# A change to a kernel

A Trainium2 kernel in Tile. Each change is traced through the code before it is run; then its result is given, and at the end why.

## The inputs

From the reference program:

~~~python
D_MODEL = 2048
BATCH = 1
SEQ = 256
DEPTH = 2
GRID_W = 64
CTX_LEN = 256
N_MIXERS = 3
EXPAND = 2
D_BRANCH = EXPAND * D_MODEL
FNET_GROUPS = 16
FNET_GROUP_DIM = D_BRANCH // FNET_GROUPS
ATTN_HEAD_DIM = 64
ATTN_Q_HEADS = D_BRANCH // ATTN_HEAD_DIM
ATTN_KV_HEADS = 8
ATTN_GROUP = ATTN_Q_HEADS // ATTN_KV_HEADS
WINDOW = 128
ATTN_BLOCK = 128
ROPE_BASE = 10000.0
GMLP_CHUNK = 128
GMLP_GROUPS = 16
GMLP_GROUP_DIM = D_BRANCH // GMLP_GROUPS
EPS = 1e-6
NEG_INF = -1e30
kernel_name = 'hybrid_fnet_swa_gmlp_prefix_dit'
_drawn_inputs = setup_inputs
def setup_inputs(seed: int = 0) -> dict:
    key = jax.random.key(seed)
    ks = jax.random.split(key, 18)
    n_of = [len(range(m, DEPTH, N_MIXERS)) for m in range(N_MIXERS)]
    kvw2 = 2 * ATTN_KV_HEADS * ATTN_HEAD_DIM
    def nrm(k, shape, s):
        return jax.random.normal(k, shape, jnp.float32) * s
    return {
        'x': nrm(ks[0], (BATCH, SEQ, D_MODEL), 1.0),
        'c': nrm(ks[1], (BATCH, D_MODEL), 1.0),
        'ctx': nrm(ks[2], (BATCH, CTX_LEN, D_MODEL), 1.0),
        'c_ctx': nrm(ks[3], (D_MODEL,), 1.0),
        'norm_g': 1.0 + nrm(ks[4], (DEPTH, D_MODEL), 0.02),
        'ada_w': nrm(ks[5], (DEPTH, D_MODEL, 3 * D_MODEL), 0.5 * D_MODEL ** -0.5),
        'ada_b': nrm(ks[6], (DEPTH, 3 * D_MODEL), 0.02),
        'w_out': nrm(ks[7], (DEPTH, D_BRANCH, D_MODEL), D_BRANCH ** -0.5),
        'fnet_w_in': nrm(ks[8], (n_of[0], D_MODEL, 2 * D_BRANCH), D_MODEL ** -0.5),
        'fnet_w_mix': nrm(ks[9], (n_of[0], FNET_GROUPS, FNET_GROUP_DIM, FNET_GROUP_DIM), FNET_GROUP_DIM ** -0.5),
        'attn_w_in': nrm(ks[10], (n_of[1], D_MODEL, 2 * D_BRANCH + kvw2), D_MODEL ** -0.5),
        'attn_sink': nrm(ks[11], (n_of[1], ATTN_Q_HEADS), 0.5),
        'gmlp_w_in': nrm(ks[12], (n_of[2], D_MODEL, 3 * D_BRANCH), D_MODEL ** -0.5),
        'gmlp_w_s': nrm(ks[13], (n_of[2], GMLP_GROUPS, GMLP_CHUNK, GMLP_CHUNK), GMLP_CHUNK ** -0.5),
        'gmlp_b_s': 1.0 + nrm(ks[14], (n_of[2], GMLP_GROUPS, GMLP_CHUNK), 0.02),
        'gmlp_ln_g': 1.0 + nrm(ks[15], (n_of[2], D_BRANCH), 0.02),
        'gmlp_ln_b': nrm(ks[16], (n_of[2], D_BRANCH), 0.02),
        'final_g': 1.0 + nrm(ks[17], (D_MODEL,), 0.02),
    }
def setup_inputs(seed=0):
    import zlib
    import numpy as np
    out = dict(_drawn_inputs(seed))
    spreads = {}
    factors = {'ctx': 4.084, 'norm_g': 8.0, 'ada_b': 4.499, 'attn_sink': 8.0, 'final_g': 2.823}
    for name, (base, spread) in spreads.items():
        noise = np.random.default_rng([zlib.crc32(name.encode()), seed]).standard_normal(out[name].shape)
        drawn = base * np.exp(spread * noise) if base else spread * noise
        out[name] = __import__('jax').numpy.asarray(drawn.astype(out[name].dtype))
    for name, factor in factors.items():
        out[name] = (out[name] * factor).astype(out[name].dtype)
    return out
~~~

## The kernel

This version passes the check below. Parts that the changes do not touch are left out, as marked.

~~~python
from contextlib import ExitStack, nullcontext
import numpy as np
import concourse.bass as bass
import concourse.tile as tile
from concourse import mybir
from concourse._compat import with_exitstack
from concourse.masks import make_identity
F32 = mybir.dt.float32
F32R = mybir.dt.float32r
AF = mybir.ActivationFunctionType
ALU = mybir.AluOpType
AX = mybir.AxisListType
P = 128
D = 2048
KT = D // P
DB = 4096
NB = DB // P
N = 256
G = 16
GD = 256
NE = 6
EPS = 1e-6
@with_exitstack
def tile_dit(ctx: ExitStack, tc: tile.TileContext, a: dict, out: bass.AP):
    nc = tc.nc
    V, S, PE, GP = nc.vector, nc.scalar, nc.tensor, nc.gpsimd
    const = ctx.enter_context(tc.tile_pool(name="const", bufs=1))
    rawp = ctx.enter_context(tc.tile_pool(name="raw", bufs=3))
    wsp = ctx.enter_context(tc.tile_pool(name="ws", bufs=6))
    actp = ctx.enter_context(tc.tile_pool(name="act", bufs=34))
    pp = ctx.enter_context(tc.tile_pool(name="ps", bufs=8, space=bass.MemoryType.PSUM))
    dram = ctx.enter_context(tc.tile_pool(name="dram", bufs=1, space=bass.MemoryType.DRAM))
    def psum():
        return pp.tile([P, 512], F32, tag="ps", name="ps")
    def raw(src, q=None):
        t = rawp.tile([P, D], F32, tag="raw", name="raw")
        n = src.shape[-1]
        last_dma[0] = (q or nc.sync).dma_start(t[:, :n], src).ins
        return t
    last_dma = [None]
    def act(dt=F32):
        return actp.tile([P, 512], dt, tag="act", name="act")
    def cload(name, shape, q=None, pool=const):
        t = pool.tile(shape, F32, tag=name, name=name)
        (q or nc.gpsimd).dma_start(t, a[name])
        return t
    def split(h, l, src):
        S.copy(h, src)
        V.tensor_tensor(l, src, h.bitcast(F32), op=ALU.subtract)
    def half_split(t, i):
        h = wsp.tile([P, 1024], F32R, tag="ws", name="wh")
        l = wsp.tile([P, 1024], F32R, tag="ws", name="wl")
        split(h, l, t[:, i * 1024 : (i + 1) * 1024])
        return h, l
    def ws_split(t):
        return [half_split(t, i) for i in range(2)]
    def mm3(o, wh, wl, xh, xl, start, stop):
        PE.matmul(o, wh, xh, start=start, stop=False)
        PE.matmul(o, wh, xl, start=False, stop=False)
        PE.matmul(o, wl, xh, start=False, stop=stop)
    def rsqrt(pool, src, w, tag):
        v = pool.tile([P, w], F32, tag=tag + "v", name=tag + "v")
        t = pool.tile([P, w], F32, tag=tag + "s", name=tag + "s")
        r = pool.tile([P, w], F32, tag=tag + "r", name=tag + "r")
        V.tensor_scalar(v, src, 1.0 / D, EPS, op0=ALU.mult, op1=ALU.add)
        GP.tensor_tensor(r, v, mhalf[:, 0:w], op=ALU.pow)
        V.tensor_tensor(t, r, r, op=ALU.mult)
        V.scalar_tensor_tensor(t, t, -0.5, v, op0=ALU.mult, op1=ALU.mult)
        V.scalar_tensor_tensor(r, t, 1.5, r, op0=ALU.add, op1=ALU.mult)
        return r
    ident = const.tile([P, P], F32, name="ident")
    make_identity(nc, ident)
    ones = const.tile([P, 1], F32, name="ones")
    GP.memset(ones, 1.0)
    mhalf = const.tile([P, 4], F32, name="mhalf")
    GP.memset(mhalf, -0.5)
    def bcast_rows(r4, dst):
        o = psum()
        for t in range(4):
            PE.matmul(o[:, t * P : (t + 1) * P], r4[:, t : t + 1].broadcast_to([P, P]), ident, start=True, stop=True)
        S.copy(dst, o)
    gs0 = const.tile([P, KT, 2], F32, name="gs0")
    sh0 = const.tile([P, KT, 2], F32, name="sh0")
    gt0 = const.tile([P, KT, 2], F32, name="gt0")
    gs1 = const.tile([P, KT, 2], F32, name="gs1")
    sh1 = const.tile([P, KT, 2], F32, name="sh1")
    gt1 = const.tile([P, KT, 1], F32, name="gt1")
    cc = cload("cc", [P, KT, 2], nc.sync)
    adab = cload("adab", [P, 2, 3, KT, 2], nc.scalar)
    ng = cload("ng", [P, 2, KT, 2], nc.scalar)
    S.activation(cc, cc, AF.Silu)
    c32 = const.tile([P, KT, 32], F32, name="c32")
    GP.memset(c32, 0.0)
    V.tensor_copy(c32[:, :, 0:2], cc)
    sel = const.tile([P, 2], F32, name="sel")
    V.tensor_reduce(sel, ident.rearrange("p (c s) -> p s c", s=32)[:, 0:2, :], axis=AX.X, op=ALU.add)
    def load_uh(g, kh, ld=raw):
        v = ld(a["wu"][g, kh])[:, : 8 * 2 * 127].rearrange("p (k s c) -> p k s c", k=8, s=2)
        m = wsp.tile([P, 8, 127], F32, tag="ws", name="wm")
        GP.tensor_tensor(m, v[:, :, 0, :], v[:, :, 1, :], op=ALU.subtract)
        V.tensor_tensor(v[:, :, 0, :], v[:, :, 0, :], v[:, :, 1, :], op=ALU.add)
        return v[:, :, 0, :], m
    def split_uh(v, m, nms=("m", "p")):
        fl = {}
        for nm, t in [(nm, {"m": m, "p": v}[nm]) for nm in nms]:
            l = wfp.tile([P, 8, 127], F32R, tag="wf", name=f"w{nm}l")
            h = wfp.tile([P, 8, 127], F32R, tag="wf", name=f"w{nm}h")
            split(h, l, t)
            fl[nm] = (h, l)
        return fl
    def load_u(g):
        return [split_uh(*f) for f in [load_uh(g, kh) for kh in range(2)]]
    lay0 = ctx.enter_context(ExitStack())
    adap = lay0.enter_context(tc.tile_pool(name="ada", bufs=1))
    r_bc = adap.tile([P, 512], F32, name="r_bc")
    hx = []
    rawx = [[None, None] for _ in range(8)]
    us = ctx.enter_context(ExitStack())
    sta = ctx.enter_context(ExitStack())
    sx = sta.enter_context(tc.tile_pool(name="sx", reuse_waits="tile", bufs=1))
    zd = [dram.tile([P, 512], F32, name=f"zd{b}") for b in range(NE)]
    wu0 = []
    with tc.tile_pool(name="st", reuse_waits="tile", bufs=1, side="right") as st:
        xn = [[act() for _ in range(4)] for _ in range(4)]
        dm = sx.tile([P, 2, N], F32, name="dm")
        for s in range(2):
            for c in range(4):
                for t in (2 * s, 2 * s + 1):
                    nc.sync.dma_start(xn[t][c], a["x2"][t * P : (t + 1) * P, c * 512 : (c + 1) * 512])
            if s == 0:
                nc.sync.dma_start(dm, a["dmat"])
        ss = st.tile([P, 4, 4], F32, name="ss")
        rr = st.tile([P, 4], F32, name="rr")
        f0 = st.tile([P, KT, 2], F32, name="f0")
        sh16 = st.tile([P, KT, 2], F32, name="sh16")
        cnt = [0]
        def raw_st(src, nb=0):
            cnt[0] += 1
            if cnt[0] % 5 < 3:
                t = rawp.tile([P, D], F32, tag="raw", name="raw")
            else:
                t = st.tile([P, D], F32, tag="raw2", name="raw2", bufs=2)
            if nb:
                nc.sync.dma_start(t[:, : nb * 512].rearrange("p (b c) -> p b c", b=nb), src)
            else:
                nc.sync.dma_start(t[:, : src.shape[-1]], src)
            return t
        def ext(dt=F32):
            return st.tile([P, 512], dt, tag="ext", name="ext", bufs=16)
        dd = []
        rend = [None]
        def norm(s):
            for c in range(4):
                t = 2 * s
                dump = wsp.tile([P, 512], F32, tag="ws", name="dump")
                S.activation(dump, xn[t][c], AF.Square, accum_out=ss[:, t, c : c + 1])
                dump = wsp.tile([P, 512], F32, tag="ws", name="dump")
                V.tensor_tensor_reduce(dump, xn[t + 1][c], xn[t + 1][c], 1.0, 0.0, ALU.mult, ALU.add, ss[:, t + 1, c : c + 1])
            q = slice(2 * s, 2 * s + 2)
            s2 = st.tile([P, 2], F32, name=f"s2{s}")
            with tc.issue_after(rend[0]) if s else nullcontext():
                V.tensor_reduce(s2, ss[:, q, :], axis=AX.X, op=ALU.add)
            r = rsqrt(st, s2, 2, f"r{s}")
            dh = sx.tile([P, 2, N], F32R, name=f"dh{s}")
            dl = sx.tile([P, 2, N], F32R, name=f"dl{s}")
            for tt in range(2):
                S.activation(dh[:, tt], dm[:, tt], AF.Copy, scale=r[:, tt : tt + 1])
                V.scalar_tensor_tensor(dl[:, tt], dm[:, tt], r[:, tt : tt + 1], dh[:, tt].bitcast(F32), op0=ALU.mult, op1=ALU.subtract)
            rend[0] = V.tensor_copy(rr[:, q], r).ins
            dd.append((dh, dl))
        def xsplit(s, c):
            xh = sx.tile([P, 2, 512], F32R, tag="xh", name="xh", bufs=2)
            xl = sx.tile([P, 2, 512], F32R, tag="xl", name="xl", bufs=2)
            for tt in range(2):
                split(xh[:, tt], xl[:, tt], xn[2 * s + tt][c])
            return xh, xl
        def dft(s, c, xs):
            xh, xl = xs
            dh, dl = dd[s]
            for kp in (2 * c, 2 * c + 1):
                o = psum()
                for kk in range(2):
                    for tt in range(2):
                        q = slice((kp % 2) * N + kk * P, (kp % 2) * N + (kk + 1) * P)
                        mm3(o[:, kk * N : (kk + 1) * N], xh[:, tt, q], xl[:, tt, q], dh[:, tt, :], dl[:, tt, :], tt == 0, tt == 1)
                rawx[kp][s] = act()
                S.copy(rawx[kp][s], o)
        xT = [[None, None] for _ in range(8)]
        def turn_x(s, c):
            for kp in (2 * c, 2 * c + 1):
                o = psum()
                for kk in range(2):
                    for tt in range(2):
                        q = slice((kp % 2) * N + kk * P, (kp % 2) * N + (kk + 1) * P)
                        PE.transpose(o[:, kk * N + tt * P : kk * N + (tt + 1) * P], xn[2 * s + tt][c][:, q], ident)
                xT[kp][s] = act()
                if s == 0 and kp % 2:
                    S.copy(xT[kp][s], o)
                else:
                    V.tensor_copy(xT[kp][s], o)
        oa = {}
        def ada(i, which, kg):
            if kg == 0:
                oa[which] = psum()
            t = raw_st(a["awp"][which, i, kg])
            for j in range(4):
                PE.matmul(oa[which][j * 32 : (j + 1) * 32, :], c32[:, kg * 4 + j, :], t[:, j * 512 : (j + 1) * 512], start=kg == 0, stop=kg == 3)
        def rows_of(which):
            rows = st.tile([P, 512], F32, tag="rows", name="rows")
            S.copy(rows, oa.pop(which))
            return rows
        def turn(i, which, rows):
            o2 = psum()
            for j in range(4):
                PE.transpose(o2[:, j * P : (j + 1) * P], rows[:, j * P : (j + 1) * P], ident)
            kq = slice(i * 4, i * 4 + 4)
            dst = gs0 if which else sh0
            mod = st.tile([P, 4, 2], F32, tag="mod", name="mod")
            V.tensor_reduce(mod, o2.rearrange("p (j r c) -> p j c r", j=4, r=4)[:, :, 0:2, :], axis=AX.X, op=ALU.add)
            V.tensor_tensor(dst[:, kq], mod, adab[:, 0, which, kq], op=ALU.add)
            if which:
                V.scalar_tensor_tensor(dst[:, kq], dst[:, kq], 1.0, ng[:, 0, kq], op0=ALU.add, op1=ALU.mult)
            else:
                V.tensor_scalar(sh16[:, kq], dst[:, kq], 16.0, None, op0=ALU.mult)
        zo, zw = [], {}
        def z_load(i):
            wa = raw_st(a["wz0"][i])
            wb = raw_st(a["wz"][0 : NE - 4, :, i * 512 : (i + 1) * 512].rearrange("b p c -> p b c"), NE - 4)
            return wa, wb
        def z_w(i, wa, wb):
            pa = [half_split(wa, j) for j in range(2)]
            pb = []
            for b in range(NE - 4):
                h, l = ext(F32R), ext(F32R)
                split(h, l, wb[:, b * 512 : (b + 1) * 512])
                pb.append((h, l))
            for j in range(4):
                zw[4 * i + j] = [
                    *(tuple(t[:, (j % 2) * 512 + b * P : (j % 2) * 512 + (b + 1) * P] for t in pa[j // 2]) for b in range(4)),
                    *(tuple(t[:, j * P : (j + 1) * P] for t in p) for p in pb),
                ]
        zx = {}
        zl_end = [None]
        def z_x(k):
            h, l = ext(F32R), ext(F32R)
            for s in range(2):
                q = slice(s * N, (s + 1) * N)
                t = xT[k // 2][s][:, (k % 2) * N : (k % 2 + 1) * N]
                V.scalar_tensor_tensor(t, t, gs0[:, k, s : s + 1], r_bc[:, q], op0=ALU.mult, op1=ALU.mult)
                S.activation(h[:, q], t, AF.Identity, bias=sh0[:, k, s : s + 1])
                zl_end[0] = V.scalar_tensor_tensor(l[:, q], t, sh0[:, k, s : s + 1], h[:, q].bitcast(F32), op0=ALU.add, op1=ALU.subtract).ins
            zx[k] = (h, l)
        def z_step(k, bs=range(NE)):
            if not zo:
                zo.extend(psum() for _ in range(NE))
            for b in bs:
                mm3(zo[b], *zw[k][b], *zx[k], k == 0, k == KT - 1)
            if NE - 1 in bs:
                zx.pop(k)
        def hx_prep(k):
            i, kk = k // 2, k % 2
            h, l = act(F32R), act(F32R)
            for s in range(2):
                q = slice(s * N, (s + 1) * N)
                rw = rawx[i][s][:, kk * N : (kk + 1) * N]
                S.activation(h[:, q], rw, AF.Copy, scale=gs0[:, k, s : s + 1])
                V.scalar_tensor_tensor(l[:, q], rw, gs0[:, k, s : s + 1], h[:, q].bitcast(F32), op0=ALU.mult, op1=ALU.subtract)
                V.scalar_tensor_tensor(f0[:, k, s : s + 1], rw[:, 0:1], gs0[:, k, s : s + 1], sh16[:, k, s : s + 1], op0=ALU.mult, op1=ALU.add)
            h, l = (x.rearrange("p (s j) -> p s j", s=2) for x in (h, l))
            V.tensor_copy(h[:, :, 0], f0[:, k, :])
            V.tensor_tensor(l[:, :, 0], f0[:, k, :], h[:, :, 0].bitcast(F32), op=ALU.subtract)
            hx.append((h, l))
        early, late = range(NE // 2), range(NE // 2, NE)
        for c in range(4):
            turn_x(0, c)
        norm(0)
        xs = xsplit(0, 0)
        dft(0, 0, xs)
        xs = xsplit(0, 1)
        dft(0, 1, xs)
        ada(0, 1, 0)
        norm(1)
        xs = xsplit(0, 2)
        dft(0, 2, xs)
        ada(0, 1, 1)
        xs = xsplit(0, 3)
        dft(0, 3, xs)
        for c in range(4):
            turn_x(1, c)
        bcast_rows(rr, r_bc)
        ada(0, 1, 2)
        dft(1, 0, xsplit(1, 0))
        ada(0, 1, 3)
        rows = rows_of(1)
        dft(1, 1, xsplit(1, 1))
        turn(0, 1, rows)
        wr = z_load(0)
        ada(0, 0, 0)
        dft(1, 2, xsplit(1, 2))
        ada(0, 0, 1)
        dft(1, 3, xsplit(1, 3))
        sta.close()
        wfp = us.enter_context(tc.tile_pool(name="wfp", reuse_waits="tile", bufs=8))
        z_w(0, *wr)
        ada(0, 0, 2)
        ada(0, 0, 3)
        turn(0, 0, rows_of(0))
        for i in range(4):
            k = 4 * i
            for j in range(4):
                z_x(k + j)
                if j == 0:
                    with tc.issue_after(zl_end[0]):
                        hx_prep(k)
            if i < 3:
                ada(i + 1, 1, 0)
                ada(i + 1, 1, 1)
            z_step(k)
            hx_prep(k + 1)
            if i < 3:
                ada(i + 1, 1, 2)
                ada(i + 1, 1, 3)
                rows = rows_of(1)
            z_step(k + 1)
            if i < 3:
                turn(i + 1, 1, rows)
                wr = z_load(i + 1)
                ada(i + 1, 0, 0)
                ada(i + 1, 0, 1)
            else:
                wur = [load_uh(0, kh, raw_st) for kh in range(2)]
            hx_prep(k + 2)
            z_step(k + 2)
            if i < 3:
                z_w(i + 1, *wr)
                ada(i + 1, 0, 2)
                ada(i + 1, 0, 3)
                rows = rows_of(0)
            else:
                wu0.extend(split_uh(*w) for w in wur)
            hx_prep(k + 3)
            z_step(k + 3, early)
            if i < 3:
                turn(i + 1, 0, rows)
            z_step(k + 3, late)
        for b in range(NE):
            z = ext()
            S.activation(z, zo[b], AF.Silu)
            nc.gpsimd.dma_start(zd[b], z)
    ua = us.enter_context(tc.tile_pool(name="ua", reuse_waits="tile", bufs=2))
    cst = ua.tile([P, 4, P], F32, name="cst", bufs=1)
    nc.scalar.dma_start(cst, a["cst"])
    ch = ua.tile([P, 4, P], F32R, name="ch", bufs=1)
    cl = ua.tile([P, 4, P], F32R, name="cl", bufs=1)
    split(ch, cl, cst)
    mk = cload("mk", [96, G], nc.scalar, adap)
    wsr = wsp.tile([P, 512], F32, tag="ws", name="wsr")
    nc.scalar.dma_start(wsr, a["wsp"])
    sph, spl = act(F32R), act(F32R)
    split(sph, spl, wsr)
    def load_m(g):
        m = ua.tile([P, 2, GD], F32, tag="m", name="m", bufs=1)
        nc.scalar.dma_start(m, a["wm"][g])
        mt = wsp.tile([P, 2, GD], F32, tag="ws", name="mt")
        lr = ua.tile([P, 2, GD], F32R, tag="ml", name="ml")
        mh = ua.tile([P, 2, GD], F32R, tag="mh", name="mh")
        V.tensor_tensor(mt[:, 0], m[:, 0], m[:, 1], op=ALU.add)
        V.tensor_tensor(mt[:, 1], m[:, 0], m[:, 1], op=ALU.subtract)
        split(mh, lr, mt)
        o = psum()
        mm3(o[:, 0:GD], ch[:, 0, :], cl[:, 0, :], mh[:, 0, :], lr[:, 0, :], True, False)
        PE.matmul(o[:, 0:GD], ch[:, 2, :], mh[:, 1, :], start=False, stop=False)
        PE.matmul(o[:, 0:GD], ch[:, 2, :], lr[:, 1, :], start=False, stop=True)
        mm3(o[:, GD : 2 * GD], ch[:, 1, :], cl[:, 1, :], mh[:, 1, :], lr[:, 1, :], True, True)
        o2 = psum()
        PE.matmul(o2[0:96, 0:GD], ch[:, 3, 0:96], mh[:, 0, :], start=True, stop=False)
        PE.matmul(o2[0:96, 0:GD], ch[:, 3, 0:96], lr[:, 0, :], start=False, stop=True)
        pqh = ua.tile([P, 512], F32R, tag="pqh", name="pqh")
        pql = ua.tile([P, 512], F32R, tag="pql", name="pql")
        split(pqh, pql, o)
        sp = ua.tile([96, GD], F32R, tag="sp", name="sp")
        S.activation(sp, o2[0:96, 0:GD], AF.Copy, scale=mk[:, g : g + 1])
        V.scalar_tensor_tensor(sp[64:96, :], o2[64:96, 0:GD], mk[64:96, g : g + 1], sp[64:96, :].bitcast(F32), op0=ALU.mult, op1=ALU.subtract)
        return pqh, pql, sp
    parts = (("m", 128, 256), ("p", 0, 130))
    fd = [dram.tile([P, 512], F32, name=f"fd{b}") for b in range(NB)]
    up = us.enter_context(tc.tile_pool(name="up", reuse_waits="tile", bufs=2))
    asp = up.tile([96, 2, 130], F32R, name="asp", bufs=1)
    for g in range(G):
        w = load_u(g) if g else wu0
        if g == 0:
            am = []
            for i in range(2):
                mh = up.tile([P, 2, P], F32R, name=f"mh{i}", bufs=1)
                ml = up.tile([P, 2, P], F32R, name=f"ml{i}", bufs=1)
                for z in (mh, ml):
                    for s in range(2):
                        S.activation(z[:, s], ident, AF.Copy, scale=0.0)
                am.append((mh, ml))
        if g:
            pqh, pql, sp = load_m(g)
        oa = {}
        def part(xs, ks=range(KT)):
            for nm, c0, c1 in xs:
                if nm not in oa:
                    oa[nm] = psum()[0:127, 0 : 2 * (c1 - c0)].rearrange("p (s j) -> p s j", s=2)
            for k in ks:
                for nm, c0, c1 in xs:
                    wh, wl = w[k // 8][nm]
                    h, l = hx[k]
                    mm3(oa[nm], wh[:, k % 8, :], wl[:, k % 8, :], h[:, :, c0:c1], l[:, :, c0:c1], k == 0, k == KT - 1)
        if g < G - 1:
            part(parts[:1])
# ... lines 414 to 416 left out
        if g == 0:
            osp = psum()[0:32, 0:260].rearrange("p (s j) -> p s j", s=2)
            for k in range(KT):
                h, l = hx[k]
                q = slice(k * 32, (k + 1) * 32)
                mm3(osp, sph[:, q], spl[:, q], h[:, :, 0:130], l[:, :, 0:130], k == 0, k == KT - 1)
            S.copy(asp[0:32], osp)
            S.copy(asp[64:96], osp)
            V.tensor_tensor(asp[32:64], osp, asp[0:32].bitcast(F32), op=ALU.subtract)
            pqh, pql, sp = load_m(0)
        mh, ml = am[g % 2]
        split(mh[0:127, :, 1:128], ml[0:127, :, 1:128], oa["m"][:, :, 1:128])
        if g < G - 1:
            if g:
                mix()
            part(parts[1:])
        ph = up.tile([127, 2, 130], F32R, tag="aph", name="aph")
        pl = up.tile([127, 2, 130], F32R, tag="apl", name="apl")
        split(ph, pl, oa["p"])
        def mix(g=g, mh=mh, ml=ml, ph=ph, pl=pl, pqh=pqh, pql=pql, sp=sp):
            for db in range(2):
                q = slice(db * P, (db + 1) * P)
                q2 = slice(GD + db * P, GD + (db + 1) * P)
                gs_ = psum()
                gv = gs_[:, 0:256].rearrange("p (s j) -> p s j", s=2)
                mm3(gv, pqh[0:127, q2], pql[0:127, q2], mh[0:127], ml[0:127], True, True)
                gc = psum()
                gcv = gc[:, 0:260].rearrange("p (s j) -> p s j", s=2)
                PE.matmul(gcv, sp[:, q], asp, start=True, stop=False)
                mm3(gcv, pqh[0:127, q], pql[0:127, q], ph, pl, False, True)
                gsb = up.tile([P, 2, P], F32, tag="gsb", name="gsb")
                S.copy(gsb, gv)
                ft = up.tile([P, 2, N], F32, tag="ft", name="ft")
                V.tensor_tensor(ft[:, :, 0:128], gcv[:, :, 0:128], gsb, op=ALU.subtract)
                V.tensor_tensor(ft[:, :, 129:256], gcv[:, :, 1:128], gsb[:, :, 1:128], op=ALU.add)
                S.copy(ft[:, :, 128:129], gcv[:, :, 128:129])
                (nc.gpsimd if g < G - 1 else nc.scalar).dma_start(fd[g * 2 + db], ft.rearrange("p s j -> p (s j)"))
        if g == G - 1:
            mix()
    us.close()
    def ada_done(i):
        layer, which, dst = ((0, 2, gt0), (1, 1, gs1), (1, 0, sh1), (1, 2, gt1))[i]
        ns = dst.shape[-1]
        V.tensor_tensor(dst, acc[:, i, 0, :, 0:ns], acc[:, i, 1, :, 0:ns], op=ALU.add)
        V.tensor_tensor(dst, dst, adab[:, layer, which, :, 0:ns], op=ALU.add)
        if (layer, which) == (1, 1):
            V.scalar_tensor_tensor(dst, dst, 1.0, ng[:, 1], op0=ALU.add, op1=ALU.mult)
    def ada_jobs():
        for pieces in ((0,), (1, 2, 3)):
            for kh in range(2):
                cb = adat.tile([P, 2, 1024], F32, tag="cb", name="cb")
                with tc.issue_after(hs_end[2]):
                    nc.gpsimd.dma_start(cb, a["crow"][:, kh].broadcast_to([P, 2, 1024]))
                with tc.issue_after(hs_end[1]):
                    S.activation(cb, cb, AF.Silu)
                for i in pieces:
                    for fg in range(8):
                        w = raw(a["adw"][i, kh, fg])
                        for f in range(2):
                            wf = w[:, f * 1024 : (f + 1) * 1024]
                            for s in range(2 if i < 3 else 1):
                                V.tensor_tensor_reduce(junk if s == 0 and i < 3 else wf, wf, cb[:, s], 1.0, 0.0, ALU.mult, ALU.add, acc[:, i, kh, fg * 2 + f, s : s + 1])
                        if kh == 1 and fg == 7:
                            ada_done(i)
                        yield
# ... lines 482 to 484 left out
    adat = lay0.enter_context(tc.tile_pool(name="adat", bufs=1))
    junk = adat.tile([P, 1024], F32, name="junk")
    acc = adat.tile([P, 4, 2, KT, 2], F32, name="acc")
    with tc.tile_pool(name="yp", reuse_waits="tile", bufs=32) as ypool:
        ys = []
        for b in range(NB):
            y = ypool.tile([P, 512], F32, tag="y", name="y")
            ys.append(y)
        hs = []
        hs_end = [None] * 3
        def make_hs(k):
            xt = act()
            hs_end[2] = nc.gpsimd.dma_start(xt, a["xT"][:, k, :]).ins
            h, l = act(F32R), act(F32R)
            for s in range(2):
                q = slice(s * N, (s + 1) * N)
                t = xt[:, q]
                V.scalar_tensor_tensor(t, t, gs0[:, k, s : s + 1], r_bc[:, q], op0=ALU.mult, op1=ALU.mult)
                hs_end[1] = S.activation(h[:, q], t, AF.Identity, bias=sh0[:, k, s : s + 1]).ins
                hs_end[0] = V.scalar_tensor_tensor(l[:, q], t, sh0[:, k, s : s + 1], h[:, q].bitcast(F32), op0=ALU.add, op1=ALU.subtract).ins
            hs.append((h, l))
        with tc.tile_pool(name="zp", reuse_waits="tile", bufs=2) as zp:
            def z_out(b, o):
                y = ys[b]
                z = zp.tile([P, 512], F32, tag="z", name="z")
                S.activation(z, o, AF.Silu)
                V.tensor_tensor(y, y, z, op=ALU.mult)
                if b >= NE + 4:
                    with tc.issue_after(hs_end[0]) if b < NE + 8 else nullcontext():
                        for _ in range(2 if b % 4 == 2 else 1):
                            next(ada)
            o4 = [psum() for _ in range(4)]
            for kg in range(4):
                wr = rawp.tile([P, D], F32, tag="raw", name="raw")
                last_dma[0] = nc.sync.dma_start(wr.rearrange("p (b c) -> p b c", b=4), a["wz"][NE - 4 : NE, :, kg * 512 : (kg + 1) * 512].rearrange("b p c -> p b c")).ins
                w = []
                for i in range(2):
                    make_hs(kg * 4 + i * 2)
                    with tc.issue_after(hs_end[0]) if kg else nullcontext(), tc.issue_after(hs_end[1]) if kg else nullcontext():
                        w.append(half_split(wr, i))
                    make_hs(kg * 4 + i * 2 + 1)
                for j in range(4):
                    k = kg * 4 + j
                    for b in range(4):
                        wh, wl = w[b // 2]
                        q = slice((b % 2) * 512 + j * P, (b % 2) * 512 + (j + 1) * P)
                        mm3(o4[b], wh[:, q], wl[:, q], hs[k][0], hs[k][1], k == 0, k == KT - 1)
            for b in range(NE + 4):
                with tc.issue_after(last_dma[0]):
                    nc.sync.dma_start(ys[b], fd[b])
            for b in range(4):
                z_out(NE + b, o4[b])
            for b in range(NE):
                z = zp.tile([P, 512], F32, tag="z", name="z")
                with tc.issue_after(last_dma[0]):
                    nc.sync.dma_start(z, zd[b])
                V.tensor_tensor(ys[b], ys[b], z, op=ALU.mult)
            for b in range(NE + 4, NB):
                w = ws_split(raw(a["wz"][b - 4]))
                with tc.issue_after(last_dma[0]):
                    nc.sync.dma_start(ys[b], fd[b])
                o = psum()
                for k in range(KT):
                    wh, wl = w[k // 8]
                    q = slice((k % 8) * P, (k % 8 + 1) * P)
                    mm3(o, wh[:, q], wl[:, q], hs[k][0], hs[k][1], k == 0, k == KT - 1)
                z_out(b, o)
        x1, sqs = [], []
        yy = {}
        def y_split0(i):
            for j in range(2):
                h, l = act(F32R), act(F32R)
                split(h, l, ys[i % 16 * 2 + j])
                yy[i, j] = (h, l)
        def evac0(k, o):
            t = xin.pop(0)
            for s in range(2):
                q = slice(s * N, (s + 1) * N)
                V.scalar_tensor_tensor(t[:, q], o[:, q], gt0[:, k, s : s + 1], t[:, q], op0=ALU.mult, op1=ALU.add)
            x1.append(t)
            t2 = act()
            S.activation(t2, t, AF.Square)
            if 0 < k < 15:
                V.tensor_tensor(sqs[0], sqs[0], t2, op=ALU.add)
            else:
                sqs.append(t2)
        xin = []
        ada_rate = {2: 2, 5: 2, 8: 2, 11: 2, 15: 0, 16: 0, 19: 2, 22: 2, 25: 2, 28: 2, 30: 0, 31: 0}
        y_split0(0)
        for i in range(32):
            sw, kg = i // 16, i % 16
            if kg == 0:
                o = [psum() for _ in range(8)]
            w = ws_split(raw(a["wo0"][sw, kg]))
            if i < 31:
                y_split0(i + 1)
            if kg >= 12:
                for k in range(sw * 8 + (kg - 12) * 2, sw * 8 + (kg - 12) * 2 + 2):
                    t = act()
                    nc.gpsimd.dma_start(t, a["xT"][:, k, :])
                    xin.append(t)
# ... lines 586 to 593 left out
    x1d = dram.tile([2, P, D], F32, name="x1d")
    gated = dram.tile([1, D], F32, name="gated")
    def x1_turn(tb, c):
        o = psum()
        for j in range(4):
            PE.transpose(o[:, j * P : (j + 1) * P], x1[c * 4 + j][:, tb * P : (tb + 1) * P], ident)
        t = act()
        S.copy(t, o)
        nc.scalar.dma_start(x1d[tb, :, c * 512 : (c + 1) * 512], t)
    o = psum()
    PE.transpose(o[0:KT, 0:P], gt1.rearrange("p k s -> p (k s)"), ident)
    gr = const.tile([KT, P], F32, name="gr")
# ... lines 606 to 620 left out
    l1c = ctx.enter_context(tc.tile_pool(name="l1c", reuse_waits="tile", bufs=1))
# ... lines 622 to 624 left out
    nsink = l1c.tile([P, 64], F32, name="nsink")
    V.tensor_scalar(nsink, sink, -1.0, None, op0=ALU.mult)
    def roped(dst, src, tb, pool, tag="rt", eng=V):
        t2 = pool.tile([P, 512], F32, tag=tag, name="rt")
        sv = src.rearrange("p (h d) -> p h d", d=64)
        eng.tensor_tensor(dst.rearrange("p (h d) -> p h d", d=64), sv, rope[:, 0, tb, :].unsqueeze(1).broadcast_to([P, 8, 64]), op=ALU.mult)
        s4 = src.rearrange("p (h a t i) -> p h a t i", a=2, t=2, i=16)
        t4 = t2.rearrange("p (h a t i) -> p h a t i", a=2, t=2, i=16)
        sn = rope[:, 1, tb, :].rearrange("p (a t i) -> p a t i", a=2, t=2)
        for t in range(2):
            eng.tensor_tensor(t4[:, :, :, t, :], s4[:, :, :, 1 - t, :], sn[:, :, t, :].unsqueeze(1).broadcast_to([P, 8, 2, 16]), op=ALU.mult)
        eng.tensor_tensor(dst, dst, t2, op=ALU.add)
    with tc.tile_pool(name="h1", reuse_waits="tile", bufs=16) as h1p:
# ... lines 638 to 640 left out
        with tc.tile_pool(name="kvp", reuse_waits="tile", bufs=2) as kvp:
            hc1 = []
            for k in range(KT):
                hx = h1p.tile([P, 512], F32R, tag="h1", name="h1")
                hc = kvp.tile([P, 512], F32R, tag="h1c", name="h1c", bufs=16)
                t = kvp.tile([P, 512], F32, tag="ht", name="ht")
# ... lines 647 to 666 left out
            for tb in range(4):
# ... lines 668 to 673 left out
                t = kvp.tile([P, 512], F32, tag="kr", name="kr", bufs=4)
# ... lines 675 to 689 left out
        with tc.tile_pool(name="at", reuse_waits="tile", bufs=2) as at:
            kk, qq, obs, szs = {}, {}, {}, {}
            defer = []
            def w1_next():
                n = kg1[0]
                kg1[0] += 1
                if n % 2 == 0:
                    raw1[0] = raw(a["wo1a"][n // 2])
                return half_split(raw1[0], n % 2)
            def y_split(k):
                if 16 <= k < 20:
                    t = act(F32R)
                else:
                    t = (h1p if k < 16 else fin[0]).tile([P, 512], F32R, tag="h1" if k < 16 else "ys", name="ys", bufs=16)
                split(t[:, 0:N], t[:, N : 2 * N], y1[k // 2][:, (k % 2) * N : (k % 2 + 1) * N])
                yh.append(t)
            def o1_step(k, os_, wh, wl):
                while len(yh) <= min(k + 2, NB - 1) and (len(yh) < 20 or fin):
                    y_split(len(yh))
                for tb in range(2):
                    mm3(os_[tb], yh[k][:, tb * P : (tb + 1) * P], yh[k][:, N + tb * P : N + (tb + 1) * P], wh, wl, k == 0, k == NB - 1)
            slot = [0]
            def prep_kk(hk):
                kkh = at.tile([P, 512], F32R, tag="kkh", name="kkh")
                kkl = at.tile([P, 512], F32R, tag="kkl", name="kkl")
                b = (hk % 2) * 64
                src = kT[hk // 2][b : b + 64, :]
                for c in (0, 64):
                    S.copy(kkh[c : c + 64, :], src)
                for c in (0, 64):
                    GP.tensor_tensor(kkl[c : c + 64, :], src, kkh[b : b + 64, :].bitcast(F32), op=ALU.subtract)
                kk[hk] = (kkh, kkl)
# ... lines 722 to 735 left out
            def q_turn(hk, p2, qr):
# ... lines 737 to 741 left out
                qa = at.tile([P, 512], F32R, tag="qa", name="qa", bufs=4)
                qb = at.tile([P, 512], F32R, tag="qb", name="qb", bufs=4)
# ... lines 744 to 769 left out
            def prep(u):
                kind, n, i, _ = u
                if kind == "o":
                    if i == 1:
                        return None
                    return w1_next()
                src = (kind, n, i // 2)
                if src not in raws1:
                    raws1[src] = raw(a["wq"][n, i // 2] if kind == "q" else a["wz1"][n])
                return half_split(raws1[src], i % 2)
            ready = {}
            def emit_unit():
# ... lines 782 to 809 left out
                else:
# ... lines 811 to 819 left out
                    if i == 1:
                        th = at.tile([P, N], F32, tag="th", name="th", bufs=3)
                        zs = at.tile([P, N], F32, tag="zs", name="zs", bufs=1)
# ... lines 823 to 829 left out
            def emit_y(blk):
                if blk not in szs or (blk, 1) not in obs or blk in ydone:
                    return
                ydone.add(blk)
                if blk % 2 == 0:
                    y1.append(act())
                V.scalar_tensor_tensor(y1[blk // 2][:, (blk % 2) * N : (blk % 2 + 1) * N], obs[blk, 1], 0.5, szs.pop(blk), op0=ALU.mult, op1=ALU.mult)
            def stage_s(i):
# ... lines 838 to 841 left out
                pt = at.tile([P, 2, 512], F32, tag="p", name="p")
                mx = at.tile([P, 2], F32, tag="mx", name="mx")
                sm = at.tile([P, 2], F32, tag="sm", name="sm")
                es = at.tile([P, 2], F32, tag="es", name="es")
# ... lines 846 to 861 left out
            def stage_t(pt):
                res = []
                for kp in range(2):
# ... lines 865 to 869 left out
                    ph = at.tile([P, 512], F32R, tag="ph", name="ph")
                    pl = at.tile([P, 512], F32R, tag="pl", name="pl")
# ... lines 872 to 874 left out
            def stage_o(i, pts):
# ... lines 876 to 883 left out
                if hh == 0:
                    obs[blk, 0] = at.tile([P, N], F32, tag="ob", name="ob", bufs=4)
                ob = obs[blk, 0]
                t = at.tile([64, N], F32, tag="ot", name="ot", bufs=1)
# ... lines 888 to 897 left out
            def filler():
                j = slot[0]
                slot[0] += 1
                emit_unit()
                if defer and defer[0][0] + 2 < j:
                    defer.pop(0)[1]()
# ... lines 904 to 916 left out
        with tc.tile_pool(name="fin", reuse_waits="tile", bufs=1) as fp:
            fin.append(fp)
            gbc = fp.tile([P, D], F32, name="gbc")
# ... lines 920 to 925 left out
            fg = fp.tile([P, D], F32, name="fg")
            nc.gpsimd.dma_start(fg, a["fg"].broadcast_to([P, D]))
            ss = fp.tile([P, 9], F32, name="ss")
            def evac(tb, cb, o, c0=0, c1=512, col=None):
                col = tb * 4 + cb if col is None else col
                q, qx = slice(cb * 512 + c0, cb * 512 + c1), slice(c0, c1)
                t, x = act()[:, 0 : c1 - c0], x2[tb][cb][:, qx]
                V.tensor_tensor(t, o[:, qx], gbc[:, q], op=ALU.mult)
                V.tensor_tensor(x, x, t, op=ALU.add)
                S.activation(t, x, AF.Square, accum_out=ss[:, col : col + 1])
                if cb < 3:
                    GP.tensor_tensor(x, x, fg[:, q], op=ALU.mult)
# ... lines 938 to 956 left out
            o = [psum() for _ in range(2)]
            def step(k, tb, wh, wl, q=slice(0, 512)):
                mm3(o[tb][:, q], yh[k][:, tb * P : (tb + 1) * P], yh[k][:, N + tb * P : N + (tb + 1) * P], wh[:, q], wl[:, q], k == 0, k == NB - 1)
            def finish(tb):
                s2 = fp.tile([P, 1], F32, tag="s2", name="s2", bufs=2)
# ... lines 962 to 1000 left out
def _perm():
    j = np.arange(N)
    return np.where(j <= 128, j, 384 - j)
# ... lines 1004 to 1008 left out
    dm = np.where(j[None, :] <= 128, np.cos(ang * ((n[:, None] * j[None, :]) % N)), np.sin(ang * ((n[:, None] * (j[None, :] - 128)) % N))) / 16.0
# ... lines 1010 to 1077 left out
_OUT = (N, D)
def kernel(**inputs):
    import concourse.bacc as bacc
    from concourse.bass_utils import run_bass_kernel_spmd
    inputs = {k: np.asarray(v) for k, v in inputs.items()}
    arrays = _layout(inputs)
    nc = bacc.Bacc("TRN2", target_bir_lowering=False, num_devices=1)
    aps = {k: nc.dram_tensor(f"in_{k}", v.shape, F32, kind="ExternalInput").ap() for k, v in arrays.items()}
    out = nc.dram_tensor("out_0", _OUT, F32, kind="ExternalOutput").ap()
    with tile.TileContext(nc, schedule_with_timeline_sim=True) as tc:
        tile_dit(tc, aps, out)
    r = run_bass_kernel_spmd(nc, [{f"in_{k}": v for k, v in arrays.items()}], core_ids=[0])
    return r.results[0]["out_0"][np.argsort(_perm())][None]
~~~

## The check

Each version is built for the chip and then run in the instruction-level simulator with its race detector on. The run must end, and the outputs must be finite and agree with the reference within bounds. A version can fail by a data race, a semaphore race, a deadlock, NaN or inf, wrong values, a read of memory that it has not written, or a refusal by the build. The simulator fills memory that was never written with NaN and refuses most reads of bytes that still belong to an earlier tile. Tile gives a tile its slot at its first write; tiles of one tag take their slots in the order in which the code first writes them, while other ready work may be reordered; a deadlock over slots is found when the kernel is built.

## Change 1, to the kernel above

~~~diff
--- before.py
+++ after.py
@@ -97,7 +97,7 @@
     def load_uh(g, kh, ld=raw):
         v = ld(a["wu"][g, kh])[:, : 8 * 2 * 127].rearrange("p (k s c) -> p k s c", k=8, s=2)
         m = wsp.tile([P, 8, 127], F32, tag="ws", name="wm")
-        GP.tensor_tensor(m, v[:, :, 0, :], v[:, :, 1, :], op=ALU.subtract)
+        V.tensor_tensor(m, v[:, :, 0, :], v[:, :, 1, :], op=ALU.subtract)
         V.tensor_tensor(v[:, :, 0, :], v[:, :, 0, :], v[:, :, 1, :], op=ALU.add)
         return v[:, :, 0, :], m
     def split_uh(v, m, nms=("m", "p")):
@@ -121,15 +121,8 @@
     zd = [dram.tile([P, 512], F32, name=f"zd{b}") for b in range(NE)]
     wu0 = []
     with tc.tile_pool(name="st", reuse_waits="tile", bufs=1, side="right") as st:
-        xn = [[act() for _ in range(4)] for _ in range(4)]
         dm = sx.tile([P, 2, N], F32, name="dm")
-        for s in range(2):
-            for c in range(4):
-                for t in (2 * s, 2 * s + 1):
-                    nc.sync.dma_start(xn[t][c], a["x2"][t * P : (t + 1) * P, c * 512 : (c + 1) * 512])
-            if s == 0:
-                nc.sync.dma_start(dm, a["dmat"])
-        ss = st.tile([P, 4, 4], F32, name="ss")
+        ss = st.tile([P, 4, 2], F32, name="ss")
         rr = st.tile([P, 4], F32, name="rr")
         f0 = st.tile([P, KT, 2], F32, name="f0")
         sh16 = st.tile([P, KT, 2], F32, name="sh16")
@@ -149,13 +142,20 @@
             return st.tile([P, 512], dt, tag="ext", name="ext", bufs=16)
         dd = []
         rend = [None]
+        xn = []
+        for t in range(4):
+            xn.append(raw_st(a["x2"][t * P : (t + 1) * P]))
+            if t == 1:
+                nc.sync.dma_start(dm, a["dmat"])
+        def square(t):
+            for c, f in enumerate((S, V)):
+                dump = wsp.tile([P, 1024], F32, tag="ws", name="dump")
+                x = xn[t][:, c * 1024 : (c + 1) * 1024]
+                if f is S:
+                    S.activation(dump, x, AF.Square, accum_out=ss[:, t, c : c + 1])
+                else:
+                    V.tensor_tensor_reduce(dump, x, x, 1.0, 0.0, ALU.mult, ALU.add, ss[:, t, c : c + 1])
         def norm(s):
-            for c in range(4):
-                t = 2 * s
-                dump = wsp.tile([P, 512], F32, tag="ws", name="dump")
-                S.activation(dump, xn[t][c], AF.Square, accum_out=ss[:, t, c : c + 1])
-                dump = wsp.tile([P, 512], F32, tag="ws", name="dump")
-                V.tensor_tensor_reduce(dump, xn[t + 1][c], xn[t + 1][c], 1.0, 0.0, ALU.mult, ALU.add, ss[:, t + 1, c : c + 1])
             q = slice(2 * s, 2 * s + 2)
             s2 = st.tile([P, 2], F32, name=f"s2{s}")
             with tc.issue_after(rend[0]) if s else nullcontext():
@@ -168,43 +168,44 @@
                 V.scalar_tensor_tensor(dl[:, tt], dm[:, tt], r[:, tt : tt + 1], dh[:, tt].bitcast(F32), op0=ALU.mult, op1=ALU.subtract)
             rend[0] = V.tensor_copy(rr[:, q], r).ins
             dd.append((dh, dl))
-        def xsplit(s, c):
-            xh = sx.tile([P, 2, 512], F32R, tag="xh", name="xh", bufs=2)
-            xl = sx.tile([P, 2, 512], F32R, tag="xl", name="xl", bufs=2)
-            for tt in range(2):
-                split(xh[:, tt], xl[:, tt], xn[2 * s + tt][c])
-            return xh, xl
-        def dft(s, c, xs):
-            xh, xl = xs
+        xs = {}
+        def xsplit(t, c):
+            h, l = act(F32R), act(F32R)
+            split(h, l, xn[t][:, c * 512 : (c + 1) * 512])
+            xs[t, c] = (h, l)
+        def dft(s, c):
+            xv = [xs.pop((2 * s + tt, c)) for tt in range(2)]
             dh, dl = dd[s]
             for kp in (2 * c, 2 * c + 1):
                 o = psum()
                 for kk in range(2):
                     for tt in range(2):
                         q = slice((kp % 2) * N + kk * P, (kp % 2) * N + (kk + 1) * P)
-                        mm3(o[:, kk * N : (kk + 1) * N], xh[:, tt, q], xl[:, tt, q], dh[:, tt, :], dl[:, tt, :], tt == 0, tt == 1)
+                        mm3(o[:, kk * N : (kk + 1) * N], xv[tt][0][:, q], xv[tt][1][:, q], dh[:, tt, :], dl[:, tt, :], tt == 0, tt == 1)
                 rawx[kp][s] = act()
                 S.copy(rawx[kp][s], o)
         xT = [[None, None] for _ in range(8)]
-        def turn_x(s, c):
-            for kp in (2 * c, 2 * c + 1):
-                o = psum()
-                for kk in range(2):
-                    for tt in range(2):
-                        q = slice((kp % 2) * N + kk * P, (kp % 2) * N + (kk + 1) * P)
-                        PE.transpose(o[:, kk * N + tt * P : kk * N + (tt + 1) * P], xn[2 * s + tt][c][:, q], ident)
-                xT[kp][s] = act()
-                if s == 0 and kp % 2:
-                    S.copy(xT[kp][s], o)
-                else:
-                    V.tensor_copy(xT[kp][s], o)
+        def turn_x(s, kps):
+            o = {kp: psum() for kp in kps}
+            for tt in range(2):
+                for kp in kps:
+                    for kk in range(2):
+                        PE.transpose(o[kp][:, kk * N + tt * P : kk * N + (tt + 1) * P], xn[2 * s + tt][:, (2 * kp + kk) * P : (2 * kp + kk + 1) * P], ident)
+            return o
+        def copy_x(s, kp, o):
+            xT[kp][s] = act()
+            if kp % 2:
+                S.copy(xT[kp][s], o)
+            else:
+                V.tensor_copy(xT[kp][s], o)
         oa = {}
+        ada_end = [None]
         def ada(i, which, kg):
             if kg == 0:
                 oa[which] = psum()
             t = raw_st(a["awp"][which, i, kg])
             for j in range(4):
-                PE.matmul(oa[which][j * 32 : (j + 1) * 32, :], c32[:, kg * 4 + j, :], t[:, j * 512 : (j + 1) * 512], start=kg == 0, stop=kg == 3)
+                ada_end[0] = PE.matmul(oa[which][j * 32 : (j + 1) * 32, :], c32[:, kg * 4 + j, :], t[:, j * 512 : (j + 1) * 512], start=kg == 0, stop=kg == 3).ins
         def rows_of(which):
             rows = st.tile([P, 512], F32, tag="rows", name="rows")
             S.copy(rows, oa.pop(which))
@@ -271,34 +272,50 @@
             V.tensor_tensor(l[:, :, 0], f0[:, k, :], h[:, :, 0].bitcast(F32), op=ALU.subtract)
             hx.append((h, l))
         early, late = range(NE // 2), range(NE // 2, NE)
-        for c in range(4):
-            turn_x(0, c)
+        square(0)
+        xsplit(0, 0)
+        xsplit(0, 1)
+        ox = turn_x(0, range(8))
+        square(1)
         norm(0)
-        xs = xsplit(0, 0)
-        dft(0, 0, xs)
-        xs = xsplit(0, 1)
-        dft(0, 1, xs)
+        xsplit(1, 0)
+        for kp in range(8):
+            copy_x(0, kp, ox[kp])
+        xsplit(1, 1)
+        dft(0, 0)
+        for c in (2, 3):
+            xsplit(0, c)
+            xsplit(1, c)
+        square(2)
+        square(3)
+        dft(0, 1)
         ada(0, 1, 0)
         norm(1)
-        xs = xsplit(0, 2)
-        dft(0, 2, xs)
+        dft(0, 2)
+        for c in range(2):
+            for t in (2, 3):
+                xsplit(t, c)
         ada(0, 1, 1)
-        xs = xsplit(0, 3)
-        dft(0, 3, xs)
-        for c in range(4):
-            turn_x(1, c)
+        dft(0, 3)
+        for kps in (range(4), range(4, 8)):
+            ox = turn_x(1, kps)
+            for kp in kps:
+                copy_x(1, kp, ox[kp])
         bcast_rows(rr, r_bc)
         ada(0, 1, 2)
-        dft(1, 0, xsplit(1, 0))
+        dft(1, 0)
+        for c in (2, 3):
+            for t in (2, 3):
+                xsplit(t, c)
         ada(0, 1, 3)
         rows = rows_of(1)
-        dft(1, 1, xsplit(1, 1))
+        dft(1, 1)
         turn(0, 1, rows)
         wr = z_load(0)
         ada(0, 0, 0)
-        dft(1, 2, xsplit(1, 2))
+        dft(1, 2)
         ada(0, 0, 1)
-        dft(1, 3, xsplit(1, 3))
+        dft(1, 3)
         sta.close()
         wfp = us.enter_context(tc.tile_pool(name="wfp", reuse_waits="tile", bufs=8))
         z_w(0, *wr)
@@ -336,13 +353,16 @@
                 ada(i + 1, 0, 2)
                 ada(i + 1, 0, 3)
                 rows = rows_of(0)
+                behind = tc.issue_after(ada_end[0])
             else:
+                behind = nullcontext()
                 wu0.extend(split_uh(*w) for w in wur)
             hx_prep(k + 3)
-            z_step(k + 3, early)
-            if i < 3:
-                turn(i + 1, 0, rows)
-            z_step(k + 3, late)
+            with behind:
+                z_step(k + 3, early)
+                if i < 3:
+                    turn(i + 1, 0, rows)
+                z_step(k + 3, late)
         for b in range(NE):
             z = ext()
             S.activation(z, zo[b], AF.Silu)
~~~

### Trace

1. Hunks in order.
 - `load_uh`: the subtract into `m` moves from `GP` to `V`; tag "ws".
 - `st` head: the sixteen `xn` act tiles and their DMAs go; `ss` becomes [P,4,2].
 - `xn` becomes four `raw_st` tiles, tags "raw" and "raw2"; `square(t)` replaces the square loop in `norm`.
 - `xsplit`/`dft`: halves go from `sx` tags "xh"/"xl" to "act" pairs kept in the dict `xs`.
 - `turn_x`/`copy_x`: transposes of several `kp` come first, then copies; up to eight PSUM tiles.
 - `ada`: keeps the last matmul in `ada_end`.
 - The prologue order changes.
 - The main loop: `z_step(k + 3)` and `turn(i + 1, 0, rows)` go under `issue_after(ada_end[0])` for i < 3.

2. `load_uh`. Are operands legal and ordered on V? All three are SBUF fp32 starting at partition 0, so the two inputs share a quadrant, the condition under which the Trainium skill's Vector page raises no hang. The following `V.tensor_tensor(v[:, :, 0, :], ...)` overwrites what the subtract reads; that is a tracked write-after-read on one tile, so Tile orders it. `m` is still written before `split_uh` reads it.

3. `raw_st` slots. `cnt` 1, 2 go to "raw" (3 slots), 3, 4 to "raw2" (2 slots). So `xn[0]`, `xn[1]` are raw and `xn[2]`, `xn[3]` raw2. Then `ada(0,1,0)` is 5, the third raw slot; `ada(0,1,1)` is 6, reusing `xn[0]`; `ada(0,1,2)` is 7, reusing `xn[1]`; `ada(0,1,3)` is 8, reusing `xn[2]`; `z_load(0)` is 9 (`xn[3]`) and 10 (the slot of 5). Does any read of `xn` come in code after its slot is handed on? `xsplit(0, 2..3)` and `xsplit(1, 2..3)` precede `dft(0, 1)`, before load 6. `turn_x(0, ...)` is earlier still. For `xn[2]` and `xn[3]`, `turn_x(1, kps)` and the last `xsplit(t, c)` loop stand before `ada(0, 1, 3)`. Every reader precedes the reuse.

4. Norm. `square(t)` writes `ss[:, t, 0]` from S and `ss[:, t, 1]` from V, over 1024 columns each. `norm(0)` follows squares 0 and 1, `norm(1)` follows 2 and 3; `ss[:, q, :]` is [P,2,2] reduced to [P,2]. All columns are written first and the sum covers 2048 columns. `dump` is 4 KiB, the ws slot size already used by `wh`. `dm` gets its DMA at t == 1, before `norm(0)`.

5. Indices. Old chunk c with `q` gave column c*512 + (kp%2)*256 + kk*128 with c = kp//2, which is kp*256 + kk*128; the new `(2 * kp + kk) * P` equals it. For kp=0, kk=0: 0; kp=3, kk=1: 896; kp=7, kk=1: 1920, ending at 2048. In `dft`, `xv[tt][0][:, q]` is [128,128] inside a 512-wide tile, and the tt order and start/stop flags match the old ones. Each key (t, c) is written once and popped once: `dft(0, 0)` follows `xsplit(0, 0)` and `xsplit(1, 0)`; `dft(1, 3)` follows (2,3) and (3,3).

6. PSUM. `turn_x(0, range(8))` first-writes all eight slots before any copy, since tt is the outer loop. Is anything else held? No PSUM tile precedes it in this scope, so eight of eight fit. `copy_x` drains them, and `dft(0, 0)` then takes slots. A later transpose into another column range of a bank leaves the earlier columns' data: a clear touches bits only, and nothing accumulates. `turn_x(1, range(4))` meets `oa[1]`: 1 + 4, then the next four wait for copies that have no dependency on them. Fine.

7. Act slots, 34. Is there a cycle? Number the tiles in code order: xs(0,0), xs(0,1) 1–4; xs(1,0) 5–6; xT s=0 7–14; xs(1,1) 15–16; rawx 17–18; xs c=2,3 19–26; rawx 27–30; xs(2..3, 0..1) 31–38; rawx 39–40; xT s=1 41–48; rawx 49–50; xs(2..3, 2..3) 51–58; rawx 59–64. Tile n needs n − 34 releases. Tile 38 needs 4: the matmuls of `dft(0, 0)` give 4. Tile 50 needs 16: all s=0 dfts give 16. Tile 54 needs 20: `dft(1, 0)` gives the last 4.

8. Tiles 55–58 need up to 24, and the last four releases come from `dft(1, 1)`, which is written later than that `xsplit`. Its matmuls read tiles 35–38 and `dd[1]`, all ready, and want two PSUM slots. Between them in code stands `ada(0, 1, 3)`, whose load waits on `xn[2]` and hence on `xsplit(2, 3)`. That would be a cycle only if PE had to take ada's matmuls first; no data edge joins them, and other ready work may be reordered, so the dft matmuls can go ahead.

9. Tiles 59–60 (`dft(1, 1)` evacuation) need 26, which takes the release by `dft(1, 2)` matmuls, again written later. Those read 51–54, ready. PSUM in tag order before them: two of `dft(1, 1)` still held, `turn`'s `o2`, `oa[0]`, then two: six, plus `oa[1]` until `rows_of` makes seven. `turn(0, 1, rows)` needs `ada(0,1,3)`, released by tile 55–56 being done. `z_load(0)` and `ada(0,0,0)` get raw slots whose readers are all done or ready. So `dft(1, 2)` runs, giving 28; tile 64 needs 30, and `dft(1, 3)` gives 32. No closed cycle, though the fit is tight.

10. Main loop start: xT 16 + rawx 16 = 32. `hx_prep(0)` takes 65–66, needing 32. `hx_prep(1)` needs 34, given by `z_x(0)`, `z_x(1)` through xT[0]. Thereafter the pattern is the unchanged code's, with xT and rawx freed in pairs.

11. `behind`. For i=0 `ada(1, 0, 3)` is cnt 24, raw2, taking the slot of 19 (`wa`). `wa` is freed by `z_w(1)`'s four half tiles: ws has 6, four held by i=0, so the second pair needs the first old pair, freed after `z_step(1)`, which is not under `behind`. The ext need is pb 4 + zx 8 + new pb 4 = 16 of 16, without `z_step(3)`. So `ada_end` never depends on the steps queued behind it. For i=1, 2 the count is shifted by 10, a multiple of 5, so the same slots apply. `ada_end[0]` is read when the context is made, after `ada(i + 1, 0, 3)`; one new context per trip. PSUM: zo 6 + oa 1 + o2 1 = 8.

12. `sx` shrinks by 16 KiB; `wfp` is unchanged and reuses that area with tile waits. No new growth elsewhere.

13. Weighing: no wrong index, unwritten read or illegal operand was found. The riskiest place is the act tag around `xsplit(2..3, 3)`; the `dft(1, 1)` matmuls over tiles already written close it, since they release four slots without needing an act tile themselves. The forecast is a pass, with slot deadlock as the residual risk.

Verdict before the run: it passes the check (chance of passing: 85 in 100).

### Result

The version passed the check.

## Why change 1 passed

A near version deadlocked:

~~~text
DeadlockException: Deadlock detected!
Tile raw2_530 (needed by I-531, InstDMACopy from kernel.py::139) is waiting for a slot of tag 'raw2' (without tag= or offset=, a tile's tag is its name) of pool 'st' (bufs=2); all of that tag's slots are held by raw2_125, raw2_127.
Tile ps_387 (needed by I-402, InstMatmult from kernel.py::193) is waiting for a slot of tag 'ps' (without tag= or offset=, a tile's tag is its name) of pool 'ps' (bufs=8); all of that tag's slots are held by ps_310, ps_380, ps_381, ps_382, ps_383, ps_384, ps_385, ps_386.
[cut]
~~~

From that version to this one:

~~~diff
--- before.py
+++ after.py
@@ -186,8 +186,8 @@
                 S.copy(rawx[kp][s], o)
         xT = [[None, None] for _ in range(8)]
-        def turn_x(s):
-            o = [psum() for _ in range(8)]
+        def turn_x(s, kps):
+            o = {kp: psum() for kp in kps}
             for tt in range(2):
-                for kp in range(8):
+                for kp in kps:
                     for kk in range(2):
                         PE.transpose(o[kp][:, kk * N + tt * P : kk * N + (tt + 1) * P], xn[2 * s + tt][:, (2 * kp + kk) * P : (2 * kp + kk + 1) * P], ident)
@@ -276,5 +276,5 @@
         xsplit(0, 0)
         xsplit(0, 1)
-        ox = turn_x(0)
+        ox = turn_x(0, range(8))
         square(1)
         norm(0)
@@ -296,9 +296,10 @@
             for t in (2, 3):
                 xsplit(t, c)
-        ox = turn_x(1)
         ada(0, 1, 1)
         dft(0, 3)
-        for kp in range(8):
-            copy_x(1, kp, ox[kp])
+        for kps in (range(4), range(4, 8)):
+            ox = turn_x(1, kps)
+            for kp in kps:
+                copy_x(1, kp, ox[kp])
         bcast_rows(rr, r_bc)
         ada(0, 1, 2)
~~~

The easiest place to break was PSUM in the second transpose round. `ada(0, 1, 0)` puts `oa[1]` in one of eight "ps" slots, and only `rows_of(1)`, after `ada(0, 1, 3)`, frees it.

The near version ran `ox = turn_x(1)` with `o = [psum() for _ in range(8)]` at that point: 1 + 8 = 9 tiles. Its message shows seven consecutive tiles, ps_380 to ps_386, and ps_310 (likely `oa[1]`) holding the slots, with ps_387 waiting. The copies could not drain them. Their act tiles follow those of `dft(0, 3)`, whose PSUM tiles come after ps_387. raw2_530 is likely the weight load of `ada(0, 1, 3)`, waiting on `xn[2]`/`xn[3]`, which the blocked transposes still read.

The passing version puts `dft(0, 3)` first and turns four at a time, each followed by `copy_x(1, kp, ox[kp])`. One plus four fits, the first copies need nothing later in the code, and each copy frees a bank. `turn_x(0, range(8))` is safe because `oa` is still empty, so all eight tiles fit, and because its copies are written before `dft(0, 0)` asks for PSUM and act slots.

The deciding rule, from the message and the stated check: tiles of a tag take slots in first-write order, and a slot frees only after the last access to its tile.

On a chip. No chip run of this version is shown, and a pass in the simulator leaves that open.

The trace in hindsight. The forecast was right. Step 6 decided it: it counted `oa[1]` beside four transposes and saw that the copies do not depend on the next group. Its words "the next four wait for copies" are false: 8 − 1 − 4 leaves three slots, so by count only the fourth must wait for a copy. Steps 7 to 9 recount correctly (64 act tiles before the loop, tile 60 needing 26 releases, tile 64 needing 30). Step 8 relies on PE work being reordered, which the stated check allows; the pass settles that doubt for the build. Step 13 ranked the act tag as riskiest, whereas the near version fell over PSUM.

To carry over. When a prologue is reordered so that several PSUM tiles are first written before any is copied out, add the accumulators still open there to the count, and check that each copy's own destination slot does not queue behind work that needs a later PSUM tile.
